# A change to a kernel

A Trainium2 kernel in Tile. Each change is traced through the code before it is run; then its result is given, and at the end why.

## The reference

~~~python
import numpy as np
def setup_inputs():
    batch, seq, dim, out_dim = 16, 1024, 512, 768
    return {
        "x": np.random.randn(batch, seq, dim).astype(np.float32),
        "gamma": np.ones(dim, dtype=np.float32),
        "weight": np.random.randn(dim, out_dim).astype(np.float32) * 0.1,
        "eps": np.float32(1e-5),
    }
def reference(x: np.ndarray, gamma: np.ndarray, weight: np.ndarray,
              eps: float) -> np.ndarray:
    rms = np.sqrt(np.mean(x ** 2, axis=-1, keepdims=True) + eps)
    x_norm = x / rms * gamma
    return np.matmul(x_norm, weight).astype(np.float32)
import numpy as _np_drawn
_drawn = setup_inputs
def setup_inputs():
    _np_drawn.random.seed(186132697)
    return _drawn()
~~~

## The kernel

This version passes the check below.

~~~python
from contextlib import ExitStack
import concourse.bass as bass
import concourse.tile as tile
from concourse import bass_utils, mybir
from concourse._compat import with_exitstack
from concourse import _compat as _cc
_cc.warn_once_per_call_stack = lambda *a, **k: None
if hasattr(_cc, "log"):
    _cc.log.warn_once_per_call_stack = lambda *a, **k: None
F32 = mybir.dt.float32
BF16 = mybir.dt.bfloat16
AF = mybir.ActivationFunctionType
P = 128
WIDE = 512
class Order:
    def __init__(self, tc):
        self.tc, self.ops = tc, []
    def add(self, proc, engine, issue, reads=(), writes=()):
        self.ops.append((proc, engine, issue, list(reads), list(writes)))
    def transfer(self, engine, issue, reads=(), writes=()):
        self.add(None, engine, issue, reads, writes)
    def emit(self):
        nc = self.tc.nc
        streams = {id(e): n for n, e in enumerate((nc.tensor, nc.vector, nc.scalar, nc.gpsimd, nc.sync))}
        writer, readers = {}, {}
        known = [dict() for _ in streams]
        clocks, needs, place, slot_of, slots = [], [], [], {}, []
        count = [0] * len(streams)
        for n, (proc, engine, _, reads, writes) in enumerate(self.ops):
            at = streams[id(engine)]
            if proc is None:
                me, turn = ("transfer", n), 1
            else:
                count[at] += 1
                me, turn = at, count[at]
            written = {writer[cell] for cell in reads + writes if cell in writer}
            read = {d for cell in writes for d in readers.get(cell, ())}
            need = []
            for d in sorted(written | read, reverse=True):
                who, when = place[d]
                if who == me and (engine is nc.tensor or d not in written):
                    continue
                if known[at].get(who, 0) < when:
                    need.append(d)
                    for k, v in clocks[d].items():
                        known[at][k] = max(known[at].get(k, 0), v)
            if proc is None:
                free = [k for k, d in enumerate(slots) if known[at].get(("transfer", d), 0)]
                if free:
                    slots[free[0]] = n
                else:
                    slots.append(n)
                slot_of[n] = ("slot", slots.index(n))
            clock = dict(known[at])
            clock[me] = turn
            place.append((me, turn))
            clocks.append(clock)
            needs.append(need)
            for cell in reads:
                readers.setdefault(cell, []).append(n)
            for cell in writes:
                writer[cell], readers[cell] = n, []
        awaited = {d for need in needs for d in need}
        seen = {who for clock in known for who in clock}
        last = [n for n, (me, _) in enumerate(place) if me not in seen and not isinstance(me, int)]
        sems, marks, done = {}, {}, {}
        for n in range(len(self.ops)):
            me = slot_of.get(n, place[n][0])
            if n in slot_of or n in awaited:
                if me not in sems:
                    sems[me] = self.tc.alloc_semaphore(f"done{len(sems)}")
                done[me] = done.get(me, 0) + (16 if n in slot_of else 1)
                marks[n] = (sems[me], done[me])
        for n, (proc, engine, issue, _, _) in enumerate(self.ops[:-1]):
            for d in needs[n]:
                engine.wait_ge(*marks[d])
            ins = issue()
            if n in marks:
                ins.then_inc(marks[n][0], 16 if n in slot_of else 1)
        return [marks[n] for n in last if n < len(self.ops) - 1], self.ops[-1][2]
@with_exitstack
def kernel_body(
    ctx: ExitStack,
    tc: tile.TileContext,
    x: bass.AP,
    gamma: bass.AP,
    weight: bass.AP,
    eps: float,
    out: bass.AP,
):
    nc = tc.nc
    PE, DVE, ACT, POOL, SP = nc.tensor, nc.vector, nc.scalar, nc.gpsimd, nc.sync
    order = Order(tc)
    def run(engine, issue, reads=(), writes=()):
        order.add(1, engine, issue, reads, writes)
    x = x.flatten_outer_dims()
    out = out.flatten_outer_dims()
    N, D = x.shape
    _, O = out.shape
    K = D // P
    NT = N // P
    NP = NT // 2
    XG, OG = 16, 8
    FIRST, START, LEAD = 2 * XG, 4, 14
    def stretches(group, parts):
        first, size, i = {}, {}, 0
        for g in range(NT // group):
            for n in parts.get(g, [group]):
                for t in range(i, i + n):
                    first[t], size[t] = i, n
                i += n
        return first, size
    last = NT // OG - 1
    x_first, x_size = stretches(OG, {0: [4, 4]})
    o_first, o_size = stretches(OG, {0: [1, 1, 2, 4], last - 1: [4, 4], last: [4, 2, 2]})
    def rows(ap, i, n):
        base, t = (i - i % OG, OG) if OG <= i < XG else (x_first[i], x_size[i]) if i < OG else (i - i % XG, XG) if i < 2 * XG else (i - i % (2 * XG), 2 * XG)
        return ap[base * P:(base + t) * P, :].rearrange("(p t) d -> p t d", t=t)[:, i - base:i - base + n, :]
    def sb(name, shape, dtype):
        return nc.alloc_sbuf_tensor(name, shape, dtype).ap()
    g_row = sb("g_row", [2, P, 2], F32)
    w_f32 = sb("w_f", [P, K, O], F32)
    w_bf = sb("w_bf", [P, K, O], BF16)
    warm = sb("warm", [P, WIDE], BF16)
    eps_sb = sb("eps_sb", [P, 1], F32)
    ident_f = sb("ident_f", [P, P], F32)
    g_sb = sb("g_sb", [P, 2, 2], F32)
    xt = [sb(f"xt{n}", [P, XG, D], F32) for n in range(2)]
    xb = [sb(f"xb{n}", [P, 8, D], BF16) for n in range(2)]
    JK = 6
    jk = [sb(f"jk{n}", [P, D], BF16) for n in range(JK)]
    xT = [sb(f"xT{n}", [P, 2, 2, P, 2], BF16) for n in range(4)]
    room = w_f32.rearrange("p k o -> p (k o)").bitcast(BF16)
    xq = [sb("xq", [P, OG, D], BF16), room[:, OG * D:OG * D + 4 * D].rearrange("p (t d) -> p t d", d=D)]
    xTq = [sb("xTq", [P, OG, 2, P, 2], BF16), room[:, :OG * D].rearrange("p (t h m c) -> p t h m c", h=2, m=P, c=2)]
    ot = [sb(f"ot{n}", [P, OG, O], F32) for n in range(3)]
    ssq = sb("ssq", [P, NT], F32)
    rms = sb("rms", [P, NT], F32)
    rstd = sb("rstd", [P, NT], F32)
    psum = nc.alloc_psum_tensor("ps", [P, 8 * WIDE], F32).ap()
    ops = [psum[:, 2 * WIDE * n:2 * WIDE * (n + 1)] for n in range(3)]
    tp = [psum[:, WIDE * n:WIDE * (n + 1)].rearrange("p (t h m) -> p t h m", t=2, h=2) for n in (6, 7)]
    def cells(name, slot, i, n=1):
        return [(name, slot, t) for t in range(i, i + n)]
    def x_of(i, n=1):
        return xt[i // XG % 2][:, i % XG:i % XG + n, :], cells("x", i // XG % 2, i % XG, n)
    def load(i):
        dst, to = x_of(i, x_size[i])
        queue = SP if i < FIRST else ACT
        order.transfer(queue, lambda: queue.dma_start(out=dst, in_=rows(x, i, x_size[i])), writes=to)
    starts = [i for i in range(NT) if x_first[i] == i]
    def load_until(i):
        while starts and starts[0] < i:
            load(starts.pop(0))
    def cast(i, n=1):
        src, of = x_of(i, n)
        s = i // 8 % 2
        run(POOL, lambda: POOL.tensor_copy(out=xb[s][:, i % 8:i % 8 + n, :], in_=src), of, cells("xb", s, i % 8, n))
    squares = [0]
    def square(i):
        src, of = x_of(i)
        n = squares[0] % JK
        squares[0] += 1
        run(ACT, lambda: ACT.activation(out=jk[n], in_=src[:, 0, :], func=AF.Square, accum_out=ssq[:, i:i + 1]),
            of, [("jk", n), ("ssq", i)])
    def root(i, n):
        s = slice(i, i + n)
        run(ACT, lambda: ACT.activation(out=rms[:, s], in_=ssq[:, s], func=AF.Sqrt, scale=1.0 / D, bias=eps_sb),
            [("ssq", t) for t in range(i, i + n)] + ["eps"], [("rms", i)])
        run(DVE, lambda: DVE.reciprocal(out=rstd[:, s], in_=rms[:, s]), [("rms", i)],
            [("rstd", t) for t in range(i, i + n)])
    def norms(i, n):
        for t in range(n):
            square(i + t)
        root(i, n)
    NORM_GROUPS = [(5, 2), (7, 4)] + [(f, 4) for f in range(11, NP - 5, 4)] + [(NP - 5, 5)]
    norm_end = {f + s - 1: (2 * f, 2 * s) for f, s in NORM_GROUPS}
    norm_turns = {3: [5], 4: [6], 5: [7, 8], 6: [9, 10], **{j: [j + 4] for j in range(7, NP - 6)}, NP - 6: [NP - 2, NP - 1]}
    def norms_of_group(j):
        square(2 * j)
        square(2 * j + 1)
        if j in norm_end:
            root(*norm_end[j])
    def bank(j, t):
        return (j + t) % 2 if j < 3 else j % 2
    def transpose_word(j, t, h):
        s, b = j // 4 % 2, bank(j, t)
        words = xb[s].rearrange("p a d -> p (a d)").bitcast(F32)
        lo = (j % 4 * 2 + t) * (D // 2) + h * P
        run(PE, lambda: PE.transpose(out=tp[b][:, t, h, :], in_=words[:, lo:lo + P], identity=ident_f),
            cells("xb", s, j % 4 * 2 + t) + ["ident"], [("tp", b)])
    xT_of = {}
    def evac(j, t=0, n=2):
        b = bank(j, t)
        src = tp[b].rearrange("p t h m -> p t (h m)").bitcast(BF16)
        dst = xT[j % 4].rearrange("p t h m c -> p t (h m c)")
        run(DVE, lambda: DVE.tensor_copy(out=dst[:, t:t + n, :], in_=src[:, t:t + n, :]),
            [("tp", b)], cells("xT", j % 4, t, n))
        for a in range(t, t + n):
            xT_of[2 * j + a] = (xT[j % 4][:, a], [("xT", j % 4, a)])
    def transpose_tile(i):
        for h in range(2):
            transpose_word(i // 2, i % 2, h)
        evac(i // 2, i % 2, 1)
    B = 32
    moves = []
    def turned_by_vector(j):
        b, at = divmod(2 * j, XG)
        return b == 1 and at >= XG - 4 or b > 1 and at >= XG - OG
    def cast_block(b):
        n = 4 if b == 1 else OG
        i = XG * (b + 1) - n
        src, of = x_of(i, n)
        q, s = (1, 1) if b == 1 else (0, b % 2)
        dead = [("w_f", k) for k in range(K)] if b == 1 else []
        run(POOL, lambda: POOL.tensor_copy(out=xq[q], in_=src), of, [("xq", q)] + dead)
        for t in range(n):
            xT_of[i + t] = (xTq[s][:, t], [("xTq", s, m) for m in range((P // B) ** 2)])
        words = xq[q].rearrange("p t d -> p (t d)").bitcast(F32).rearrange("p (a w) -> p a w", w=P)
        turned = xTq[s][:, :n].rearrange("p t h m c -> p (t h m c)").bitcast(F32).rearrange("p (a m) -> p a m", m=P)
        for m in range((P // B) ** 2):
            tokens, features = B * (m // (P // B)), B * (m % (P // B))
            moves.append((turned[features:features + B, :, tokens:tokens + B],
                          words[tokens:tokens + B, :, features:features + B], q, s, m))
    def move(dst, src, q, s, m):
        run(DVE, lambda: DVE.transpose(out=dst, in_=src), [("xq", q)], [("xTq", s, m)])
    def move_some(n):
        for _ in range(min(n, len(moves))):
            move(*moves.pop(0))
    def scale(engine, dst, src, r, reads, writes):
        if engine is ACT:
            run(ACT, lambda: ACT.mul(out=dst, in_=src, mul=r), reads, writes)
        else:
            run(DVE, lambda: DVE.tensor_single_scalar(out=dst, in_=src, scalar=r, op=mybir.AluOpType.mult), reads, writes)
    turns = iter(range(NT + 1))
    def accumulator():
        return next(turns) % 3
    def store(i):
        first, n = o_first[i], o_size[i]
        s = first // OG % 3
        if i == first + n - 1:
            src = ot[s][:, first % OG:first % OG + n, :]
            order.transfer(SP, lambda: SP.dma_start(out=rows(out, first, n), in_=src), reads=cells("ot", s, first % OG, n))
    def hold(lhsT, of):
        run(PE, lambda: PE.ldweights(lhsT), of)
    def product(dst, lhsT, rhs, start, stop, reads, writes):
        run(PE, lambda: PE.add_instruction(mybir.InstMatmult(
            name=nc.get_next_instruction_name(), engine=mybir.EngineType.PE,
            ins=[PE.lower_ap(rhs), PE.lower_ap(lhsT)], outs=[PE.lower_ap(dst)],
            start_tensor_calc=start, stop_tensor_calc=stop, tile_size=(P, P), tile_position=(0, 0), ldweights=False)),
            reads, writes)
    def matmuls(i, a, ks, feed=None):
        block, of = xT_of[i]
        for k in ks:
            lhsT = block[:, k // 2, :, k % 2]
            hold(lhsT, of)
            for half, lo, hi in ((0, 0, WIDE), (1, WIDE, O)):
                product(ops[a][:, lo:hi], lhsT, w_bf[:, k, lo:hi], k == 0, k == K - 1,
                        of + [("w", k, half)], [("ops", a, half)])
            if feed:
                feed()
    def finish_tile(i, a, engine):
        s = i // OG % 3
        before = [("ot", s, i % OG - 1)] if i == o_first[i] + o_size[i] - 1 else []
        scale(engine, ot[s][:, i % OG, :], ops[a][:, :O], rstd[:, i:i + 1],
              [("ops", a, 0), ("ops", a, 1), ("rstd", i)] + before, [("ot", s, i % OG)])
        store(i)
    def feeder(pairs, gaps, alone=False):
        queue = [(j, t, h) for j in pairs for t in range(2) for h in range(2)]
        calls = iter(gaps)
        def feed():
            for _ in range(next(calls)):
                j, t, h = queue.pop(0)
                transpose_word(j, t, h)
                if alone and h == 1:
                    evac(j, t, 1)
                elif (t, h) == (1, 1):
                    evac(j)
        return feed
    order.transfer(ACT, lambda: ACT.dma_start(out=g_row, in_=gamma.rearrange("(h w c) -> h w c", w=P, c=2)), writes=["g_row"])
    run(ACT, lambda: ACT.preload_act_table(AF.Sqrt))
    wv = weight.rearrange("(h w c) o -> w h (c o)", w=P, c=2)
    def load_weights(h):
        order.transfer(SP, lambda: SP.dma_start(out=w_f32[:, 2 * h:2 * h + 2, :].rearrange("p c o -> p (c o)"), in_=wv[:, h, :]),
                       writes=[("w_f", 2 * h), ("w_f", 2 * h + 1)])
    load_until(4)
    load_weights(0)
    load_weights(1)
    load_until(FIRST)
    run(DVE, lambda: DVE.memset(warm, 0.0), [], ["warm"])
    run(DVE, lambda: DVE.memset(eps_sb, float(eps)), [], ["eps"])
    run(POOL, lambda: POOL.memset(ident_f, 0.0), [], ["ident"])
    run(POOL, lambda: POOL.affine_select(out=ident_f, in_=ident_f, compare_op=mybir.AluOpType.not_equal, fill=1.0, base=0,
                                         pattern=[[-1, P]], channel_multiplier=1), ["ident"], ["ident"])
    spare = accumulator()
    def warm_up(n):
        hold(warm[:, :P], ["warm"])
        for _ in range(n):
            product(ops[spare][:, :WIDE], warm[:, :P], warm, True, True, ["warm"], [("ops", spare, 0)])
    def weights(k, engine, lo=0, hi=O):
        halves = [half for half in range(2) if lo <= half * WIDE < hi]
        scale(engine, w_bf[:, k, lo:hi], w_f32[:, k, lo:hi], g_sb[:, k % 2, k // 2:k // 2 + 1],
              [("w_f", k), "g"], [("w", k, half) for half in halves])
    def turn_gamma(c):
        run(PE, lambda: PE.transpose(out=tp[0][:, 0, 0, 2 * c:2 * c + 2], in_=g_row[:, :, c], identity=ident_f[:2, :2]),
            ["g_row", "ident"], [("tp", 0)])
    warm_up(6)
    for c in range(2):
        turn_gamma(c)
    run(DVE, lambda: DVE.tensor_copy(out=g_sb.rearrange("p c h -> p (c h)"), in_=tp[0][:, 0, 0, :4]), [("tp", 0)], ["g"])
    cast(0)
    cast(1)
    cast(2, 2)
    norms(0, 2)
    warm_up(2)
    transpose_tile(0)
    transpose_tile(1)
    warm_up(2)
    weights(0, DVE, 0, WIDE)
    weights(0, DVE, WIDE, O)
    weights(1, ACT)
    acc = [accumulator() for _ in range(2)]
    for i in range(2):
        matmuls(i, acc[i], [0, 1])
    weights(2, DVE)
    weights(3, ACT)
    norms(2, 2)
    cast(4, 2)
    matmuls(0, acc[0], [2, 3])
    finish_tile(0, acc[0], ACT)
    matmuls(1, acc[1], [2, 3], feeder([1], [2, 2], alone=True))
    finish_tile(1, acc[1], DVE)
    cast(6, 2)
    mid, one, two, both = ([0, 0, 1, 1, 0, 1, 1, 0], [1, 1, 0, 1, 1, 0, 0, 0], [1, 0, 1, 0, 1, 0, 1, 0],
                           [1, 1, 1, 1, 1, 1, 1, 1])
    MOVES = [3, 3, 2, 0, 0, 2, 3, 3]
    for j in range(1, NP):
        if j in (1, 2):
            cast(4 * j + 4, 4)
        elif j == 4:
            cast(16, 8)
        elif j == 6:
            cast(24, 4)
        elif j % 8 == 2 and j + 6 < NP:
            cast(2 * j + 12, 8)
        if j == 7:
            cast_block(1)
        elif j % 8 == 3 and 8 < j < NP - 8:
            cast_block((j + 5) // 8)
        if 8 <= j < 14:
            move_some(3)
        elif j >= 14:
            move_some(MOVES[j % 8])
        if j < 4:
            norms(2 * j + 2, 2)
        for pair in norm_turns.get(j, []):
            norms_of_group(pair)
        if j == START or j > START and (j + LEAD) % 4 == 0:
            load_until(2 * XG + OG if j == START else 2 * (j + LEAD) + OG)
        if j < 3:
            feed = feeder([j + 1], mid if j == 1 else one, alone=j == 1)
        elif j == 3:
            feed = feeder([4, 5], both)
        elif j + 2 < NP and not turned_by_vector(j + 2):
            feed = feeder([j + 2], two)
        else:
            feed = None
        for i, engine in ((2 * j, ACT), (2 * j + 1, ACT if j % 8 == 0 and j >= 2 * 8 else DVE)):
            a = accumulator()
            matmuls(i, a, range(K), feed)
            finish_tile(i, a, engine)
    with tc.tile_critical():
        left, last_store = order.emit()
    with tc.tile_critical() as others:
        for sem, count in left:
            ACT.wait_ge(sem, count)
    behind = SP.nop().ins
    ordered = mybir.DependencyInfo(mybir.DependencyClass.NoSync, mybir.DependencyReason.SCHED_ONLY)
    tc.add_manual_dep(behind, others.name, ordered)
    ins = last_store().ins
    tc.add_manual_dep(ins, behind.name, ordered)
    tc.declare_no_dep(ins, others, reason="ScalarE only waits for the stores ahead of the last")
_INS = ['x', 'gamma', 'weight', 'eps']
_OUTS = [((16, 1024, 768), 'float32')]
_NUMBERS = {'eps': 9.999999747378752e-06}
def kernel(**inputs):
    import numpy as _np
    import concourse.bacc as _bacc
    import concourse.tile as _tile
    from concourse import mybir as _mybir
    from concourse.bass_utils import run_bass_kernel_spmd as _run
    nc = _bacc.Bacc("TRN2", target_bir_lowering=False, num_devices=1)
    arrays, args = {}, []
    for name in _INS:
        if name in _NUMBERS:
            args.append(_NUMBERS[name])
            continue
        a = _np.ascontiguousarray(inputs[name])
        if a.dtype.kind in "iu":
            a = a.astype(_np.int64)
        arrays[f"in_{name}_dram"] = a
        args.append(nc.dram_tensor(f"in_{name}_dram", a.shape, _mybir.dt.from_np(a.dtype), kind="ExternalInput").ap())
    for i, (shape, dtype) in enumerate(_OUTS):
        dt = _mybir.dt.from_np(_np.dtype(dtype))
        args.append(nc.dram_tensor(f"out_{i}_dram", shape, dt, kind="ExternalOutput").ap())
    with _tile.TileContext(nc) as tc:
        kernel_body(tc, *args)
    r = _run(nc, [arrays], core_ids=[0])
    got = tuple(r.results[0][f"out_{i}_dram"] for i in range(len(_OUTS)))
    return got[0]
~~~

## The check

Each version is built for the chip and then run in the instruction-level simulator with its race detector on. The run must end, and the outputs must be finite and agree with the reference within bounds. A version can fail by a data race, a semaphore race, a deadlock, NaN or inf, wrong values, a read of memory that it has not written, or a refusal by the build. The simulator fills memory that was never written with NaN and refuses most reads of bytes that still belong to an earlier tile. Tile gives a tile its slot at its first write; tiles of one tag take their slots in the order in which the code first writes them, while other ready work may be reordered; a deadlock over slots is found when the kernel is built.

## Change 1, to the kernel above

~~~diff
--- before.py
+++ after.py
@@ -102,6 +102,7 @@
     NP = NT // 2
     XG, OG = 16, 8
     FIRST, START, LEAD = 2 * XG, 4, 14
+    XTS, OTS, JKS = 3, 4, 10
     def stretches(group, parts):
         first, size, i = {}, {}, 0
         for g in range(NT // group):
@@ -118,25 +119,23 @@
         return ap[base * P:(base + t) * P, :].rearrange("(p t) d -> p t d", t=t)[:, i - base:i - base + n, :]
     def sb(name, shape, dtype):
         return nc.alloc_sbuf_tensor(name, shape, dtype).ap()
-    g_row = sb("g_row", [2, P, 2], F32)
-    w_f32 = sb("w_f", [P, K, O], F32)
     w_bf = sb("w_bf", [P, K, O], BF16)
-    warm = sb("warm", [P, WIDE], BF16)
     eps_sb = sb("eps_sb", [P, 1], F32)
     ident_f = sb("ident_f", [P, P], F32)
     g_sb = sb("g_sb", [P, 2, 2], F32)
     xt = [sb(f"xt{n}", [P, XG, D], F32) for n in range(2)]
     xb = [sb(f"xb{n}", [P, 8, D], BF16) for n in range(2)]
-    JK = 6
-    jk = [sb(f"jk{n}", [P, D], BF16) for n in range(JK)]
-    xT = [sb(f"xT{n}", [P, 2, 2, P, 2], BF16) for n in range(4)]
-    room = w_f32.rearrange("p k o -> p (k o)").bitcast(BF16)
-    xq = [sb("xq", [P, OG, D], BF16), room[:, OG * D:OG * D + 4 * D].rearrange("p (t d) -> p t d", d=D)]
-    xTq = [sb("xTq", [P, OG, 2, P, 2], BF16), room[:, :OG * D].rearrange("p (t h m c) -> p t h m c", h=2, m=P, c=2)]
-    ot = [sb(f"ot{n}", [P, OG, O], F32) for n in range(3)]
+    jk = [sb(f"jk{n}", [P, D], BF16) for n in range(JKS)]
+    xT = [sb(f"xT{n}", [P, 2, 2, P, 2], BF16) for n in range(XTS)]
+    xq = sb("xq", [P, 4, D], BF16)
+    xTq = sb("xTq", [P, 4, 2, P, 2], BF16)
+    ot = [sb(f"ot{n}", [P, OG, O], F32) for n in range(OTS)]
     ssq = sb("ssq", [P, NT], F32)
-    rms = sb("rms", [P, NT], F32)
     rstd = sb("rstd", [P, NT], F32)
+    w_f32 = ot[-1][:, :K, :]
+    warm = ot[-1][:, K, :].bitcast(BF16)[:, :WIDE]
+    g_row = ot[-1][:2, K + 1, :2 * P].rearrange("h (w c) -> h w c", c=2)
+    opening = [("w_f", k) for k in range(K)] + ["warm", "g_row"]
     psum = nc.alloc_psum_tensor("ps", [P, 8 * WIDE], F32).ap()
     ops = [psum[:, 2 * WIDE * n:2 * WIDE * (n + 1)] for n in range(3)]
     tp = [psum[:, WIDE * n:WIDE * (n + 1)].rearrange("p (t h m) -> p t h m", t=2, h=2) for n in (6, 7)]
@@ -159,15 +158,15 @@
     squares = [0]
     def square(i):
         src, of = x_of(i)
-        n = squares[0] % JK
+        n = squares[0] % JKS
         squares[0] += 1
         run(ACT, lambda: ACT.activation(out=jk[n], in_=src[:, 0, :], func=AF.Square, accum_out=ssq[:, i:i + 1]),
             of, [("jk", n), ("ssq", i)])
     def root(i, n):
         s = slice(i, i + n)
-        run(ACT, lambda: ACT.activation(out=rms[:, s], in_=ssq[:, s], func=AF.Sqrt, scale=1.0 / D, bias=eps_sb),
+        run(ACT, lambda: ACT.activation(out=ssq[:, s], in_=ssq[:, s], func=AF.Sqrt, scale=1.0 / D, bias=eps_sb),
             [("ssq", t) for t in range(i, i + n)] + ["eps"], [("rms", i)])
-        run(DVE, lambda: DVE.reciprocal(out=rstd[:, s], in_=rms[:, s]), [("rms", i)],
+        run(DVE, lambda: DVE.reciprocal(out=rstd[:, s], in_=ssq[:, s]), [("rms", i)],
             [("rstd", t) for t in range(i, i + n)])
     def norms(i, n):
         for t in range(n):
@@ -193,40 +192,35 @@
     def evac(j, t=0, n=2):
         b = bank(j, t)
         src = tp[b].rearrange("p t h m -> p t (h m)").bitcast(BF16)
-        dst = xT[j % 4].rearrange("p t h m c -> p t (h m c)")
+        dst = xT[j % XTS].rearrange("p t h m c -> p t (h m c)")
         run(DVE, lambda: DVE.tensor_copy(out=dst[:, t:t + n, :], in_=src[:, t:t + n, :]),
-            [("tp", b)], cells("xT", j % 4, t, n))
+            [("tp", b)], cells("xT", j % XTS, t, n))
         for a in range(t, t + n):
-            xT_of[2 * j + a] = (xT[j % 4][:, a], [("xT", j % 4, a)])
+            xT_of[2 * j + a] = (xT[j % XTS][:, a], [("xT", j % XTS, a)])
     def transpose_tile(i):
         for h in range(2):
             transpose_word(i // 2, i % 2, h)
         evac(i // 2, i % 2, 1)
     B = 32
-    moves = []
-    def turned_by_vector(j):
-        b, at = divmod(2 * j, XG)
-        return b == 1 and at >= XG - 4 or b > 1 and at >= XG - OG
-    def cast_block(b):
-        n = 4 if b == 1 else OG
-        i = XG * (b + 1) - n
-        src, of = x_of(i, n)
-        q, s = (1, 1) if b == 1 else (0, b % 2)
-        dead = [("w_f", k) for k in range(K)] if b == 1 else []
-        run(POOL, lambda: POOL.tensor_copy(out=xq[q], in_=src), of, [("xq", q)] + dead)
-        for t in range(n):
-            xT_of[i + t] = (xTq[s][:, t], [("xTq", s, m) for m in range((P // B) ** 2)])
-        words = xq[q].rearrange("p t d -> p (t d)").bitcast(F32).rearrange("p (a w) -> p a w", w=P)
-        turned = xTq[s][:, :n].rearrange("p t h m c -> p (t h m c)").bitcast(F32).rearrange("p (a m) -> p a m", m=P)
-        for m in range((P // B) ** 2):
-            tokens, features = B * (m // (P // B)), B * (m % (P // B))
-            moves.append((turned[features:features + B, :, tokens:tokens + B],
-                          words[tokens:tokens + B, :, features:features + B], q, s, m))
-    def move(dst, src, q, s, m):
-        run(DVE, lambda: DVE.transpose(out=dst, in_=src), [("xq", q)], [("xTq", s, m)])
-    def move_some(n):
-        for _ in range(min(n, len(moves))):
-            move(*moves.pop(0))
+    quad_moves = []
+    def quad_of(j):
+        return j // 2 if (2 * j) % XG >= XG - 4 and 2 * j >= XG else None
+    def cast_quad(q):
+        src, of = x_of(4 * q, 4)
+        run(POOL, lambda: POOL.tensor_copy(out=xq, in_=src), of, ["xq"])
+        for t in range(4):
+            xT_of[4 * q + t] = (xTq[:, t], [("xTq", n) for n in range((P // B) ** 2)])
+        words = xq.rearrange("p t d -> p (t d)").bitcast(F32).rearrange("p (a w) -> p a w", w=P)
+        turned = xTq.rearrange("p t h m c -> p (t h m c)").bitcast(F32).rearrange("p (a m) -> p a m", m=P)
+        for tokens in range(0, P, B):
+            for features in range(0, P, B):
+                quad_moves.append((turned[features:features + B, :, tokens:tokens + B],
+                                   words[tokens:tokens + B, :, features:features + B], len(quad_moves)))
+    def move(dst, src, n):
+        run(DVE, lambda: DVE.transpose(out=dst, in_=src), ["xq"], [("xTq", n)])
+    def move_quad(n):
+        for _ in range(min(n, len(quad_moves))):
+            move(*quad_moves.pop(0))
     def scale(engine, dst, src, r, reads, writes):
         if engine is ACT:
             run(ACT, lambda: ACT.mul(out=dst, in_=src, mul=r), reads, writes)
@@ -237,7 +231,7 @@
         return next(turns) % 3
     def store(i):
         first, n = o_first[i], o_size[i]
-        s = first // OG % 3
+        s = first // OG % OTS
         if i == first + n - 1:
             src = ot[s][:, first % OG:first % OG + n, :]
             order.transfer(SP, lambda: SP.dma_start(out=rows(out, first, n), in_=src), reads=cells("ot", s, first % OG, n))
@@ -260,10 +254,10 @@
             if feed:
                 feed()
     def finish_tile(i, a, engine):
-        s = i // OG % 3
+        s = i // OG % OTS
         before = [("ot", s, i % OG - 1)] if i == o_first[i] + o_size[i] - 1 else []
         scale(engine, ot[s][:, i % OG, :], ops[a][:, :O], rstd[:, i:i + 1],
-              [("ops", a, 0), ("ops", a, 1), ("rstd", i)] + before, [("ot", s, i % OG)])
+              [("ops", a, 0), ("ops", a, 1), ("rstd", i)] + before, [("ot", s, i % OG)] + (opening if i == OG * (OTS - 1) else []))
         store(i)
     def feeder(pairs, gaps, alone=False):
         queue = [(j, t, h) for j in pairs for t in range(2) for h in range(2)]
@@ -333,24 +327,17 @@
     cast(6, 2)
     mid, one, two, both = ([0, 0, 1, 1, 0, 1, 1, 0], [1, 1, 0, 1, 1, 0, 0, 0], [1, 0, 1, 0, 1, 0, 1, 0],
                            [1, 1, 1, 1, 1, 1, 1, 1])
-    MOVES = [3, 3, 2, 0, 0, 2, 3, 3]
     for j in range(1, NP):
         if j in (1, 2):
             cast(4 * j + 4, 4)
-        elif j == 4:
-            cast(16, 8)
-        elif j == 6:
-            cast(24, 4)
-        elif j % 8 == 2 and j + 6 < NP:
-            cast(2 * j + 12, 8)
-        if j == 7:
-            cast_block(1)
-        elif j % 8 == 3 and 8 < j < NP - 8:
-            cast_block((j + 5) // 8)
-        if 8 <= j < 14:
-            move_some(3)
-        elif j >= 14:
-            move_some(MOVES[j % 8])
+        elif j % 8 == 4 and j + 4 < NP:
+            cast(2 * j + 8, 8)
+        elif j % 8 == 6 and j + 2 < NP:
+            cast(2 * j + 12, 4)
+        if (2 * j + 2) % XG == 0 and 2 * j + 2 < NT:
+            cast_quad((2 * j + 2 + XG - 4) // 4)
+        elif 2 * j >= XG:
+            move_quad(3)
         if j < 4:
             norms(2 * j + 2, 2)
         for pair in norm_turns.get(j, []):
@@ -361,11 +348,11 @@
             feed = feeder([j + 1], mid if j == 1 else one, alone=j == 1)
         elif j == 3:
             feed = feeder([4, 5], both)
-        elif j + 2 < NP and not turned_by_vector(j + 2):
+        elif j + 2 < NP and quad_of(j + 2) is None:
             feed = feeder([j + 2], two)
         else:
             feed = None
-        for i, engine in ((2 * j, ACT), (2 * j + 1, ACT if j % 8 == 0 and j >= 2 * 8 else DVE)):
+        for i, engine in ((2 * j, ACT), (2 * j + 1, DVE)):
             a = accumulator()
             matmuls(i, a, range(K), feed)
             finish_tile(i, a, engine)
~~~

### Trace

1. Hunks in order.
 - Constants `XTS, OTS, JKS = 3, 4, 10` are added.
 - Allocations: `g_row`, `w_f`, `warm`, `rms` and `room` go. `jk` becomes 10 buffers, `xT` 3, `ot` 4. `xq` and `xTq` become single 4-tile buffers. `w_f32`, `warm` and `g_row` become views of `ot[3]`, and the cell list `opening` is added.
 - `square` rotates by `JKS`. `root` works in place in `ssq`.
 - `evac` indexes `j % XTS`.
 - `cast_block`/`move_some` become `cast_quad`/`move_quad`, with cells "xq" and ("xTq", n).
 - `store` and `finish_tile` use `% OTS`, and tile 24 also writes `opening`.
 - The main loop gets a new cast schedule, three moves per trip, the `quad_of` test, and every odd tile scaled on DVE.

2. Space, bytes per partition. `w_bf` 6144, `xt` 65536, `xb` 16384, `jk` 10240, `xT` 3*2048 = 6144, `xq` 4096, `xTq` 4096, `ot` 4*24576 = 98304: 210944. Adding `ident_f` 512, `ssq` 512, `rstd` 512, `eps_sb` 4 and `g_sb` 16 gives 212500, or 212544 if small ones are padded to 32. The Trainium skill's SBUF page gives 224 KiB less 16 KiB of descriptor scratch, about 208 KiB = 212992. That leaves roughly 450 bytes. It fits by the printed numbers; small builder constants are not printed, so some risk remains.

3. Shapes of the views. `ot[-1]` is [128, 8, 768] F32. `w_f32` takes slots 0..3, and `w_f32[:, 2h:2h+2, :]` merges to [128, 1536] contiguously. `warm` is slot 4, 768 F32 = 1536 BF16, first 512 taken. `g_row` is slot 5, partitions 0..1, 256 F32 split as 128 by 2. The three do not overlap, and `bitcast` of an offset slice already occurs on `tp[b]`.

4. Does anything write `ot[3]` while the opening data is still live? Groups 0, 1, 2 use `ot[0..2]`; group 3 starts at tile 24, `24 // 8 % 4 = 3`. Condition `i == OG * (OTS - 1)` is 24, so ACT's scale there waits for the readers of w_f, warm and g_row.

5. Tiles 25..31 do not list `opening`. Tile 25 is DVE writing slot 1, whose old reader is `weights(1, ACT)`. Chain: that op writes ("w", 1, half). PE's product for tile 0, k=1 reads it and so waits. PE's product for tile 25 is later in PE order, and DVE waits on ("ops", a, half) of tile 25. Slot 3 (tile 27, DVE) has the same chain through `weights(3, ACT)`. Slot 2 (tile 26, ACT) passes from DVE's `weights(2, DVE)` through PE to ACT. Slots 4 and 5 (tiles 28 and 29) replace bytes read only by PE, much earlier in its queue, and the TensorE page has matmuls completing in program order. The weight and gamma DMAs were awaited by those readers. Every overwrite has a real wait chain.

6. In-place root. `square(i)` writes ("ssq", i); `root` reads those cells, and on ACT a same-engine read-after-write gets a wait, because only `engine is nc.tensor or d not in written` skips. It writes the same columns and marks ("rms", i). `reciprocal` reads `ssq[:, s]` under ("rms", i), hence after. No later square touches those columns: each tile is squared once. The new bytes lack an "ssq" write cell, yet no other operation uses them.

7. `xT` with three slots. Before the loop, pair 0 uses slot 0 and pair 1 slot 1. j=1 fills pair 2, slot 2. j=2 fills pair 3, slot 0, pair 0 being finished. j=3 multiplies pair 3 from slot 0 and fills pairs 4 and 5 in slots 1 and 2, whose old pairs 1 and 2 are done in program order. j=4 multiplies slot 1 and fills pair 6 in slot 0. j=14 fills pair 16 in slot 1, last used by pair 13. The cells carry `j % XTS`, so the DVE write waits on PE's readers.

8. Which tiles are cast? Opening casts cover 0..7. j=1 gives 8..11, j=2 gives 12..15, j=4 gives 16..23, j=6 gives 24..27, j=12 gives 32..39, j=14 gives 40..43. Last ones: j=52 gives 112..119, j=54 gives 120..123; j=60 and j=62 are excluded. `quad_of` is set for pairs 14, 15, 22, 23, ..., 62, 63. `cast_quad` at j=7 takes (16+12)//4 = 7, tiles 28..31; at j=15, 11, tiles 44..47; at j=55, 31, tiles 124..127. All tiles are covered once.

9. `xb` reuse. j=4 overwrites xb[0] after pairs 0..3, the last transposed at j=2. Pair 8 is transposed at j=6, after that cast. j=6 overwrites the first half of xb[1], pairs 4 and 5, read at j=3. j=12 overwrites pairs 8..11, the last read at j=9; pair 16 is transposed at j=14. Order holds.

10. `xt` reuse against later casts. Loads: j=4 brings 32..39, j=6 40..47, j=10 48..55, j=14 56..63. The last overwrites 24..31. Tiles 28..31 were cast at j=7 and pair 15 squared at j=11. j=10 overwrites 16..23: cast at j=4, pair 11 squared at j=7. j=22 overwrites 40..47: quad cast at j=15, pair 23 squared at j=19. At the end j=46 reaches `load_until(128)`, before cast 31 at j=55. No cast reads a tile ahead of its load.

11. Quad moves. At j=7, 16 entries numbered 0..15 by `len(quad_moves)` on an empty list. j=8..12 issue 15 and j=13 the last. Tiles 28 and 29 multiply at j=14, reading all 16 ("xTq", n) cells. j=15 refills `xq` after all moves; j=16 starts overwriting `xTq`, waiting on PE's reads from j=14 and 15. Last: moves at j=56..61, use at j=62. Views: 4*512 BF16 = 1024 words = 8 blocks of 128; each move is [32, 8, 32] on both sides, 32 by 32 blocks in SBUF, one input, as the VectorE page allows.

12. Stores and semaphores. Group g uses `ot[g % 4]` in both functions; group 4 waits on group 0's stores through the cells. A transfer slot is reused only when the issuer knows its completion. Unseen stores go to `left` for ACT. The final operation is still the store of tiles 126 and 127, now from `ot[3]`, both cells written; its ordering outside the critical section is unchanged. Waits name only earlier operations, so no cycle forms.

13. Leftover names: `JK`, `rms`, `room`, `turned_by_vector`, `MOVES` and `moves` have no remaining use. PSUM banks, accumulators and start flags are untouched.

14. Weighing. No fault was found. The riskiest new access is tile 25's DVE write over the w_f bytes without `opening`, closed by its read of ("ops", a, 0) behind PE's earlier wait on ("w", 1, half). The remaining doubt is the roughly 450-byte margin of step 2. The forecast is a pass, with a space refusal as the main alternative.

Verdict before the run: it passes the check (chance of passing: 88 in 100).

### Result

The version passed the check. It also gave the right result on a Trainium2 chip.

## Why change 1 passed

A near version gave wrong values:

~~~text
output 0 (16, 1024, 768): relative error 6.249e-02 (under 2e-2 is asked for); farthest at (3, 589, 210): 4.298971176147461 for -2.711294174194336
~~~

From that version to this one (the hunks that bear on the fault; 9 others are left out):

~~~diff
--- before.py
+++ after.py
@@ -128,14 +126,15 @@
     xt = [sb(f"xt{n}", [P, XG, D], F32) for n in range(2)]
     xb = [sb(f"xb{n}", [P, 8, D], BF16) for n in range(2)]
-    JK = 6
-    jk = [sb(f"jk{n}", [P, D], BF16) for n in range(JK)]
-    xT = [sb(f"xT{n}", [P, 2, 2, P, 2], BF16) for n in range(4)]
-    room = w_f32.rearrange("p k o -> p (k o)").bitcast(BF16)
-    xq = [xb[1], sb("xq", [P, OG, D], BF16), room[:, OG * D:OG * D + 4 * D].rearrange("p (t d) -> p t d", d=D)]
-    xTq = [sb("xTq", [P, OG, 2, P, 2], BF16), room[:, :OG * D].rearrange("p (t h m c) -> p t h m c", h=2, m=P, c=2)]
-    ot = [sb(f"ot{n}", [P, OG, O], F32) for n in range(3)]
+    jk = [sb(f"jk{n}", [P, D], BF16) for n in range(JKS)]
+    xT = [sb(f"xT{n}", [P, 2, 2, P, 2], BF16) for n in range(XTS)]
+    xq = sb("xq", [P, 4, D], BF16)
+    xTq = sb("xTq", [P, 4, 2, P, 2], BF16)
+    ot = [sb(f"ot{n}", [P, OG, O], F32) for n in range(OTS)]
     ssq = sb("ssq", [P, NT], F32)
-    rms = sb("rms", [P, NT], F32)
     rstd = sb("rstd", [P, NT], F32)
+    w_f32 = ot[-1][:, :K, :]
+    warm = ot[-1][:, K, :].bitcast(BF16)[:, :WIDE]
+    g_row = ot[-1][:2, K + 1, :2 * P].rearrange("h (w c) -> h w c", c=2)
+    opening = [("w_f", k) for k in range(K)] + ["warm", "g_row"]
     psum = nc.alloc_psum_tensor("ps", [P, 8 * WIDE], F32).ap()
     ops = [psum[:, 2 * WIDE * n:2 * WIDE * (n + 1)] for n in range(3)]
@@ -210,29 +203,23 @@
         evac(i // 2, i % 2, 1)
     B = 32
-    moves = []
-    OCTS = 3
-    def turned_by_vector(j):
-        b, at = divmod(2 * j, XG)
-        return b > 0 and at >= XG - (4 if b < OCTS else OG)
-    def cast_block(b):
-        n = 4 if b < OCTS else OG
-        i = XG * (b + 1) - n
-        src, of = x_of(i, n)
-        q, s = 2 if b < OCTS else b % 2, b % 2
-        room_of = [("w_f", k) for k in range(K)] if q == 2 else cells("xb", 1, 0, OG) if q == 0 else ["xq"]
-        run(POOL, lambda: POOL.tensor_copy(out=xq[q], in_=src), of, room_of)
-        for t in range(n):
-            xT_of[i + t] = (xTq[s][:, t], [("xTq", s, m) for m in range((P // B) ** 2)])
-        words = xq[q].rearrange("p t d -> p (t d)").bitcast(F32).rearrange("p (a w) -> p a w", w=P)
-        turned = xTq[s][:, :n].rearrange("p t h m c -> p (t h m c)").bitcast(F32).rearrange("p (a m) -> p a m", m=P)
-        for m in range((P // B) ** 2):
-            tokens, features = B * (m // (P // B)), B * (m % (P // B))
-            moves.append((turned[features:features + B, :, tokens:tokens + B],
-                          words[tokens:tokens + B, :, features:features + B], room_of[:n], s, m))
-    def move(dst, src, of, s, m):
-        run(DVE, lambda: DVE.transpose(out=dst, in_=src), of, [("xTq", s, m)])
-    def move_some(n):
-        for _ in range(min(n, len(moves))):
-            move(*moves.pop(0))
+    quad_moves = []
+    def quad_of(j):
+        return j // 2 if (2 * j) % XG >= XG - 4 and 2 * j >= XG else None
+    def cast_quad(q):
+        src, of = x_of(4 * q, 4)
+        run(POOL, lambda: POOL.tensor_copy(out=xq, in_=src), of, ["xq"])
+        for t in range(4):
+            xT_of[4 * q + t] = (xTq[:, t], [("xTq", n) for n in range((P // B) ** 2)])
+        words = xq.rearrange("p t d -> p (t d)").bitcast(F32).rearrange("p (a w) -> p a w", w=P)
+        turned = xTq.rearrange("p t h m c -> p (t h m c)").bitcast(F32).rearrange("p (a m) -> p a m", m=P)
+        for tokens in range(0, P, B):
+            for features in range(0, P, B):
+                quad_moves.append((turned[features:features + B, :, tokens:tokens + B],
+                                   words[tokens:tokens + B, :, features:features + B], len(quad_moves)))
+    def move(dst, src, n):
+        run(DVE, lambda: DVE.transpose(out=dst, in_=src), ["xq"], [("xTq", n)])
+    def move_quad(n):
+        for _ in range(min(n, len(quad_moves))):
+            move(*quad_moves.pop(0))
     def scale(engine, dst, src, r, reads, writes):
         if engine is ACT:
@@ -344,36 +331,27 @@
         if j in (1, 2):
             cast(4 * j + 4, 4)
-        elif j in (4, 12):
+        elif j % 8 == 4 and j + 4 < NP:
             cast(2 * j + 8, 8)
-        elif j in (6, 14):
+        elif j % 8 == 6 and j + 2 < NP:
             cast(2 * j + 12, 4)
-        elif j % 8 == 3 and 8 * OCTS - 8 < j < NP - 8:
-            cast(2 * j + 10, 8)
-        if j in (7, 13):
-            cast_block(j // 6)
-        elif j % 8 == 2 and 8 * OCTS - 8 < j < NP - 8:
-            cast_block((j + 6) // 8)
-        while inverts:
-            invert(*inverts.pop(0))
+        if (2 * j + 2) % XG == 0 and 2 * j + 2 < NT:
+            cast_quad((2 * j + 2 + XG - 4) // 4)
+        elif 2 * j >= XG:
+            move_quad(3)
         if j < 4:
             norms(2 * j + 2, 2)
         for pair in norm_turns.get(j, []):
             norms_of_group(pair)
-        if j < 8:
-            while inverts:
-                invert(*inverts.pop(0))
-        if j in (START, START + 2) or j > START + 2 and j % 4 == 0:
-            load_until(2 * (j + LEAD) + OG if j > START + 2 else 2 * XG + OG * (j - START + 2) // 2)
-        moves_now = 0 if j < 8 else 1 if j == 13 else 3 if j < 8 * OCTS - 4 else (2, 2, 2, 2, 0, 3, 3, 2)[j % 8]
-        move_some(moves_now)
+        if j == START or j > START and (j + LEAD) % 4 == 0:
+            load_until(2 * XG + OG if j == START else 2 * (j + LEAD) + OG)
         if j < 3:
             feed = feeder([j + 1], mid if j == 1 else one, alone=j == 1)
         elif j == 3:
             feed = feeder([4, 5], both)
-        elif j + 2 < NP and not turned_by_vector(j + 2):
+        elif j + 2 < NP and quad_of(j + 2) is None:
             feed = feeder([j + 2], two)
         else:
             feed = None
-        for i, engine in ((2 * j, ACT), (2 * j + 1, ACT if j % 8 in (0, 2) and j >= 8 * OCTS else DVE)):
+        for i, engine in ((2 * j, ACT), (2 * j + 1, DVE)):
             a = accumulator()
             matmuls(i, a, range(K), feed)
~~~

The tightest place is the single `xq`: a quad's 16 moves must all be issued before the next `cast_quad`. `Order` adds waits from the sequence in which the code adds operations. A move added after the next cast therefore reads the new data, properly ordered, with no race to report. This rule comes from the code. Here j=7 casts tiles 28..31, `move_quad(3)` issues 15 moves at j=8..12 and the last at j=13, j=14 finds an empty list, and j=15 refills `xq`.

The near version breaks this. Blocks 1 and 2 both take `xq[2]`. Moves at j=8..12 make 15, and j=13 calls `cast_block(j // 6)`, block 2, before `move_some(moves_now)` issues move 16. That move (m=15, tokens and words 96..127) turns tiles 44..47 into tiles 28..31.

The message agrees. Row 3*1024+589 = 3661 lies 1613 into the group based at tile 16, so it is tile 29, partition 100. A quarter of the features is wrong in 4*32 = 128 of 16384 rows, so sqrt(2 * 1/4 * 1/128) = 0.0625 is expected, against 6.249e-02 reported.

The kernel before the change was protected because `cast_block(2)` at j=11 filled `xq[0]` while block 1 was in `xq[1]`.

The trace in hindsight. The forecast was right. Step 11 decided it: it counts 15 moves by j=12, the last at j=13 and the refill of `xq` at j=15, which is exactly what the near version violates. Step 14 ranks tile 25's write over the `w_f` bytes as the riskiest access; that chain holds, but the near version's fault lay in the move schedule. Recounting gives 212500 bytes against about 208 KiB, and the pass settles step 2's doubt about space.

To carry over. When a transpose through a staging buffer is spread over loop trips, count the moves issued before the next cast into that buffer, including their order within a trip; dependencies derived from issue order make a late move read the wrong tile without any race.
